# A change to a kernel

A Trainium2 kernel in Tile. Each change is traced through the code before it is run; then its result is given, and at the end why.

## The inputs

From the reference program:

~~~python
D_MODEL = 1024
BATCH = 1
SEQ = 512
DEPTH = 1
DEC_BATCH = 1
DEC_SEQ = 512
PAST_LEN = 128
A_HEADS = 8
A_KV_HEADS = 2
A_HEAD_DIM = 64
WINDOW = 128
BLOCK = 128
B_HEADS = 8
Q_LORA = 256
KV_LORA = 128
QK_NOPE = 64
QK_ROPE = 32
V_HEAD = 64
D_FF = 2816
CONV_W = 3
ROPE_THETA = 10000.0
EPS = 1e-6
NEG_INF = -1e30
A_Q = A_HEADS * A_HEAD_DIM
A_KV = A_KV_HEADS * A_HEAD_DIM
B_QK = QK_NOPE + QK_ROPE
IN_SPLITS = (A_Q, A_Q + A_KV, A_Q + 2 * A_KV, A_Q + 2 * A_KV + Q_LORA, A_Q + 2 * A_KV + Q_LORA + KV_LORA, A_Q + 2 * A_KV + Q_LORA + KV_LORA + QK_ROPE, A_Q + 2 * A_KV + Q_LORA + KV_LORA + QK_ROPE + D_MODEL)
IN_TOTAL = A_Q + 2 * A_KV + Q_LORA + KV_LORA + QK_ROPE + 2 * D_MODEL
kernel_name = 'hybrid_swa_mla_convffn_adaln_encoder'
_drawn_inputs = setup_inputs
def setup_inputs(seed: int = 0) -> dict:
    key = jax.random.key(seed)
    ks = jax.random.split(key, 32)
    f32 = jnp.float32
    def nrm(k, shape, fan_in):
        return jax.random.normal(k, shape, f32) * (fan_in ** -0.5)
    def gain(k, shape):
        return 1.0 + 0.1 * jax.random.normal(k, shape, f32)
    def small(k, shape, scale):
        return scale * jax.random.normal(k, shape, f32)
    L = DEPTH
    return {
        'x_prompt': jax.random.normal(ks[0], (BATCH, SEQ, D_MODEL), f32),
        'x_sample': jax.random.normal(ks[1], (DEC_BATCH, DEC_SEQ, D_MODEL), f32),
        'c_prompt': jax.random.normal(ks[2], (BATCH, D_MODEL), f32),
        'c_sample': jax.random.normal(ks[3], (DEC_BATCH, D_MODEL), f32),
        'w_ada': nrm(ks[4], (L, D_MODEL, 6 * D_MODEL), D_MODEL),
        'b_ada': small(ks[5], (L, 6 * D_MODEL), 0.02),
        'g_attn': gain(ks[6], (L, D_MODEL)),
        'w_in': nrm(ks[7], (L, D_MODEL, IN_TOTAL), D_MODEL),
        'gq_a': gain(ks[8], (L, A_HEAD_DIM)),
        'gk_a': gain(ks[9], (L, A_HEAD_DIM)),
        'sink_a': small(ks[10], (L, A_HEADS), 0.5),
        'g_cq': gain(ks[11], (L, Q_LORA)),
        'w_uq': nrm(ks[12], (L, Q_LORA, B_HEADS * B_QK), Q_LORA),
        'g_ckv': gain(ks[13], (L, KV_LORA)),
        'w_ukv': nrm(ks[14], (L, KV_LORA, B_HEADS * (QK_NOPE + V_HEAD)), KV_LORA),
        'gq_b': gain(ks[15], (L, B_QK)),
        'gk_b': gain(ks[16], (L, B_QK)),
        'w_o_a': nrm(ks[17], (L, A_Q, D_MODEL), A_Q),
        'w_o_b': nrm(ks[18], (L, B_HEADS * V_HEAD, D_MODEL), B_HEADS * V_HEAD),
        'w_out': nrm(ks[19], (L, D_MODEL, D_MODEL), D_MODEL),
        'g_ffn': gain(ks[20], (L, D_MODEL)),
        'w_up': nrm(ks[21], (L, D_MODEL, 2 * D_FF), D_MODEL),
        'conv_w': nrm(ks[22], (L, CONV_W, 2 * D_FF), CONV_W),
        'conv_b': small(ks[23], (L, 2 * D_FF), 0.02),
        'w_down': nrm(ks[24], (L, D_FF, D_MODEL), D_FF),
    }
def setup_inputs(seed=0):
    import zlib
    import numpy as np
    out = dict(_drawn_inputs(seed))
    spreads = {}
    factors = {'g_attn': 3.547,
     'gq_a': 8.0,
     'gk_a': 8.0,
     'sink_a': 8.0,
     'g_cq': 8.0,
     'g_ckv': 3.028,
     'gq_b': 8.0,
     'gk_b': 8.0,
     'conv_b': 4.791}
    for name, (base, spread) in spreads.items():
        noise = np.random.default_rng([zlib.crc32(name.encode()), seed]).standard_normal(out[name].shape)
        drawn = base * np.exp(spread * noise) if base else spread * noise
        out[name] = __import__('jax').numpy.asarray(drawn.astype(out[name].dtype))
    for name, factor in factors.items():
        out[name] = (out[name] * factor).astype(out[name].dtype)
    return out
~~~

## The kernel

This version passes the check below. Parts that the changes do not touch are left out, as marked.

~~~python
from contextlib import ExitStack
import concourse.bass as bass
import concourse.tile as tile
from concourse import mybir
from concourse.masks import make_identity
from concourse._compat import with_exitstack
F32 = mybir.dt.float32
F32R = mybir.dt.float32r
BF16 = mybir.dt.bfloat16
AF = mybir.ActivationFunctionType
ALU = mybir.AluOpType
AX = mybir.AxisListType
PSUM = bass.MemoryType.PSUM
DRAM = bass.MemoryType.DRAM
D = 1024
NB = 2
S = 512
TOK = NB * S
NT = S // 128
KD = D // 128
AH, AKV, AD = 8, 2, 64
QL, KVL = 256, 128
BH, NOPE, ROPE, VH = 8, 64, 32, 64
BQK = NOPE + ROPE
ZA = AH * AD + 2 * AKV * AD
ZB = QL + KVL + ROPE
ZW = ZA + ZB
ZC = ((0, ZB), (ZB, 384), (ZB + 384, 384))
PW = 2 * (BQK + BQK + VH)
GW = 4 * AD + 2 * AD
FF = 2816
NP = FF // 128
EPS = 1e-6
BIG = -1e30
@with_exitstack
def encoder_block(ctx, tc, x, c_t, w_ada0, b_col, w_ada, b_ada, cols, w_z, w_g, gains, tabs, sink,
                  w_uq, w_ukv, w_o, w_out, w_up, conv, w_down, out):
    nc = tc.nc
    V, A, G, PE, SY = nc.vector, nc.scalar, nc.gpsimd, nc.tensor, nc.sync
    const = ctx.enter_context(tc.tile_pool(name="const", bufs=1))
    dram = ctx.enter_context(tc.tile_pool(name="dram", bufs=1, space=DRAM))
    qa_d = dram.tile([TOK, AKV, GW], F32, name="qa_d")
    qb_d = dram.tile([TOK, BH // 2, PW], F32, name="qb_d")
    gate_d = dram.tile([NB, KD, 128, 2, S], F32, name="gate_d")
    o_d = dram.tile([NB, 8, 128, S], F32, name="o_d")
    g_d = dram.tile([NB, NP, 128, S], F32, name="g_d")
    x1_d = dram.tile([TOK, D], F32, name="x1_d")
    gt_d = dram.tile([2, NB, D], F32, name="gt_d")
    ident = const.tile([128, 128], F32, name="ident")
    make_identity(nc, ident)
    colt = const.tile([128, 16], F32, name="colt")
    SY.dma_start(colt, cols)
    mod = const.tile([128, 48, NB], F32, name="mod")
    a1 = const.tile([128, KD, NB], F32, name="a1")
    a2 = const.tile([128, KD, NB], F32, name="a2")
    gcol = const.tile([128, 2], F32, name="gcol")
    V.memset(gcol, 1.0)
    SY.dma_start(gcol[0:NOPE, 0:1], gains[2 * AD:2 * AD + NOPE].unsqueeze(1))
    SY.dma_start(gcol[0:NOPE, 1:2], gains[2 * AD + BQK:2 * AD + BQK + NOPE].unsqueeze(1))
    def split_pool(hi, lo, raw):
        G.tensor_scalar(out=hi, in0=raw, scalar1=1.0, scalar2=0.0, op0=ALU.mult, op1=ALU.add)
        G.tensor_sub(lo, raw, hi.bitcast(F32))
    def split_fast(hi, lo, raw):
        A.copy(hi, raw)
        V.tensor_sub(lo, raw, hi.bitcast(F32))
    def mm3(ps, lh, ll, rh, rl, first, last):
        PE.matmul(ps, lhsT=lh, rhs=rh, start=first, stop=False)
        PE.matmul(ps, lhsT=lh, rhs=rl, start=False, stop=False)
        PE.matmul(ps, lhsT=ll, rhs=rh, start=False, stop=last)
    def rsqrt(pool, a, width):
        y = pool.tile([128, 16], F32, name="rsq_y", bufs=2)[:, :width]
        u = pool.tile([128, 16], F32, name="rsq_u", bufs=2)[:, :width]
        A.activation(y, a, AF.Sqrt)
        V.reciprocal(y, y)
        V.tensor_mul(u, a, y)
        V.tensor_mul(u, u, y)
        V.tensor_scalar(out=u, in0=u, scalar1=-0.5, scalar2=1.5, op0=ALU.mult, op1=ALU.add)
        V.tensor_mul(a, y, u)
    def mean_eps(a, ss, n):
        V.tensor_scalar(out=a, in0=ss, scalar1=1.0 / n, scalar2=EPS, op0=ALU.mult, op1=ALU.add)
    def bcast(ap, dim, shape):
        return ap.unsqueeze(dim).broadcast_to(shape)
    def modulated(pool, pst, xts, b, a, sh, h_hi, h_lo, k):
        ps = pst.tile([128, S], F32, name="pst")
        for j in range(NT):
            PE.transpose(ps[:, j * 128:(j + 1) * 128], xts[j](k), ident)
        tmp = pool.tile([128, S], F32, name="tmp", bufs=2)
        A.activation(tmp, ps, AF.Identity, scale=a[:, k, b:b + 1], bias=mod[:, sh + k, b:b + 1])
        V.tensor_copy(h_hi[:, k, :], tmp)
        V.tensor_sub(h_lo[:, k, :], tmp, h_hi[:, k, :].bitcast(F32))
    hp = ctx.enter_context(tc.tile_pool(name="hp", bufs=4))
    def hblk(name, shape=None, dt=F32R):
        return hp.tile(shape or [128, KD, S], dt, name=name, tag="h")
# ... lines 94 to 97 left out
    with ExitStack() as st:
        zp = st.enter_context(tc.tile_pool(name="zp", bufs=1))
        psz = st.enter_context(tc.tile_pool(name="psz", bufs=2, space=PSUM))
        psa = st.enter_context(tc.tile_pool(name="psa", bufs=1, space=PSUM))
        c_in = zp.tile([128, KD, NB], F32, name="c_in")
        SY.dma_start(c_in, c_t)
        c_s = zp.tile([128, KD, 32], F32, name="c_s")
        G.memset(c_s, 0.0)
        A.activation(c_s[:, :, 0:NB], c_in, AF.Silu)
        bcol = zp.tile([128, 2 * KD], F32, name="bcol")
        SY.dma_start(bcol, b_col)
        def ada():
            for part in range(2):
                br = zp.tile([128, 512], F32, name="br")
                SY.dma_start(br, b_ada[part])
                ps = psa.tile([128, 512], F32, name="psa")
                for k in range(KD):
                    w = zp.tile([128, KD, 4, 64], F32, name="w_ada", bufs=3).rearrange("p a b c -> p (a b c)")
                    SY.dma_start(w, w_ada[part, k])
                    for j in range(4):
                        PE.matmul(ps[32 * j:32 * j + 32, :], lhsT=c_s[:, k, :], rhs=w[:, 512 * j:512 * (j + 1)],
                                  start=k == 0, stop=k == KD - 1)
                    yield
                row = br
                V.tensor_add(row, ps, br)
                pt = psa.tile([128, 512], F32, name="psa")
# ... lines 124 to 132 left out
            for b in range(NB):
                V.scalar_tensor_tensor(out=a2[:, :, b], in0=mod[:, 32:32 + KD, b], scalar=1.0,
                                       in1=colt[:, KD:2 * KD], op0=ALU.add, op1=ALU.mult)
        def table(tc_, ts_, off, dim, g0):
            SY.dma_start(tc_, tabs[:, off:off + dim].rearrange("(i p) d -> p i d", p=128))
            SY.dma_start(ts_, tabs[:, off + dim:off + 2 * dim].rearrange("(i p) d -> p i d", p=128))
            g = zp.tile([128, dim], F32, name="g_tab", bufs=2)
            SY.dma_start(g, gains[g0:g0 + dim].partition_broadcast(128))
            h = dim // 2
            V.tensor_mul(tc_, tc_, bcast(g, 1, [128, NT, dim]))
            V.tensor_mul(ts_[:, :, 0:h], ts_[:, :, 0:h], bcast(g[:, h:dim], 1, [128, NT, h]))
            V.tensor_mul(ts_[:, :, h:dim], ts_[:, :, h:dim], bcast(g[:, 0:h], 1, [128, NT, h]))
        urs = st.enter_context(ExitStack())
        ur = urs.enter_context(tc.tile_pool(name="ur", bufs=1, side="right"))
        tcb = ur.tile([128, NT, 2, ROPE], F32, name="tcb")
        tsb = ur.tile([128, NT, 2, ROPE], F32, name="tsb")
        for m in range(2):
            table(tcb[:, :, m], tsb[:, :, m], 2 * AD, ROPE, 2 * AD + m * BQK + NOPE)
        tca = zp.tile([128, NT, 2, AD], F32, name="tca")
        tsa = zp.tile([128, NT, 2, AD], F32, name="tsa")
        for m in range(2):
            table(tca[:, :, m], tsa[:, :, m], 0, AD, (1 - m) * AD)
        gbc = ur.tile([128, QL + KVL], F32, name="gbc")
        SY.dma_start(gbc, gains[2 * AD + 2 * BQK:2 * AD + 2 * BQK + QL + KVL].partition_broadcast(128))
        uq = ur.tile([128, 2, 2, BH * BQK], F32R, name="uq")
        ukv = ur.tile([128, 2, BH * 128], F32R, name="ukv")
        def weights(c0, cw, k0=0, n=KD):
            tiles = []
            for k in range(k0, k0 + n, 2):
                raw = zp.tile([128, 2, ZB], F32, name="wz_raw", bufs=2)
                SY.dma_start(raw[:, :, :cw], w_z[:, k:k + 2, c0:c0 + cw])
                for j in range(2):
                    w = zp.tile([128, 2, ZB], F32R, name="wz", bufs=10)
                    split_pool(w[:, 0, :cw], w[:, 1, :cw], raw[:, j, :cw])
                    tiles.append(w)
            return tiles
        with ExitStack() as s0:
            wk = s0.enter_context(tc.tile_pool(name="t0", bufs=1, side="right"))
            pst = s0.enter_context(tc.tile_pool(name="pst", bufs=3, space=PSUM))
            pz2 = s0.enter_context(tc.tile_pool(name="pz2", bufs=2, space=PSUM))
            xn = [None] * (2 * NT)
            def norm(t):
                xt = wk.tile([128, D], F32, name="xt", bufs=2 * NT)
                SY.dma_start(xt, x[t * 128:(t + 1) * 128, :])
                ss = wk.tile([128, 2], F32, name="ss", bufs=4)
                for q in range(2):
                    junk = wk.tile([128, S], F32, name="tmp", bufs=2)
                    A.activation(junk, xt[:, q * S:(q + 1) * S], AF.Square, accum_out=ss[:, q:q + 1])
                r = wk.tile([128, 1], F32, name="r", bufs=4)
                V.tensor_add(r, ss[:, 0:1], ss[:, 1:2])
                mean_eps(r, r, D)
                rsqrt(wk, r, 1)
                V.tensor_scalar(out=xt, in0=xt, scalar1=r, scalar2=None, op0=ALU.mult)
                xn[t] = lambda k, xt=xt: xt[:, k * 128:(k + 1) * 128]
            for t in range(NT):
                norm(t)
            tiles = []
            acc = [(psz if t < 2 else pz2).tile([128, 512], F32, name="psz" if t < 2 else "pz2") for t in range(NT)]
            cw = ZC[0][1]
            for k in range(KD):
                w = zp.tile([128, KD, 4, 64], F32, name="w_ada", bufs=3)
# ... lines 194 to 198 left out
                ps = psa.tile([128, 64], F32, name="psa")
# ... lines 200 to 203 left out
                row = wk.tile([128, 64], F32, name="row0", bufs=2)
                V.tensor_copy(row, ps)
                pt = psa.tile([64, 128], F32, name="psa")
# ... lines 207 to 212 left out
                V.scalar_tensor_tensor(out=a1[:, k, :], in0=mod[:, KD + k, :], scalar=1.0,
                                       in1=colt[:, k:k + 1].broadcast_to([128, NB]), op0=ALU.add, op1=ALU.mult)
                modulated(wk, pst, xn[:NT], 0, a1, 0, h_hi[0], h_lo[0], k)
                for t in range(NT):
# ... lines 217 to 221 left out
            for k in range(4):
                rw = zp.tile([128, 2, ZB], F32, name="wz_raw", bufs=2).rearrange("p a n -> p (a n)")
# ... lines 224 to 231 left out
            for t in range(NT):
                zo = zp.tile([128, ZB], F32, name="zo", bufs=4)
                A.copy(zo[:, :cw], acc[t][:, :cw])
                zfirst.append(zo)
        with ExitStack() as s0:
            bst = s0.enter_context(ExitStack())
            wk = bst.enter_context(tc.tile_pool(name="prepb", bufs=1))
            ppr = bst.enter_context(tc.tile_pool(name="ppr", bufs=1, space=PSUM))
            ppq = bst.enter_context(tc.tile_pool(name="ppq", bufs=2, space=PSUM))
            def rope(eng, out_, src, tc_, ts_, shape, dim, nm, bufs=1):
                h = dim // 2
                ix = (slice(None),) * (len(shape) - 1)
                t1 = wk.tile(shape, F32, name=f"t1{nm}", tag="t1" if dim == AD else "t1" + nm, bufs=bufs)
                t2 = wk.tile(shape, F32, name=f"t2{nm}", tag="t2" if dim == AD else "t2" + nm, bufs=bufs)
                eng.tensor_mul(t1, src, tc_)
                eng.tensor_mul(t2[ix + (slice(0, h),)], src[ix + (slice(h, dim),)], ts_[ix + (slice(0, h),)])
                eng.tensor_mul(t2[ix + (slice(h, dim),)], src[ix + (slice(0, h),)], ts_[ix + (slice(h, dim),)])
                eng.tensor_add(out_, t1, t2)
            def z_tile(t, tiles, cw):
                b, i = divmod(t, NT)
                sl = slice(i * 128, (i + 1) * 128)
                ps = psz.tile([128, 512], F32, name="psz")
                for k in range(KD):
                    mm3(ps[:, :cw], h_hi[b][:, k, sl], h_lo[b][:, k, sl], tiles[k][:, 0, :cw], tiles[k][:, 1, :cw],
                        k == 0, k == KD - 1)
                zo = zp.tile([128, ZB], F32, name="zo", bufs=4)
                A.copy(zo[:, :cw], ps[:, :cw])
                return zo
            def prep_b(t, zt):
                i = t % NT
                ss = wk.tile([128, 3], F32, name="ssb", bufs=3)
                for j, (c0, c1) in enumerate(((0, QL), (QL, QL + KVL), (QL + KVL, ZB))):
                    jc = wk.tile([128, QL], F32, name="jc", tag="t1", bufs=1)
                    A.activation(jc[:, :c1 - c0], zt[:, c0:c1], AF.Square, accum_out=ss[:, j:j + 1])
                rc = wk.tile([128, 2], F32, name="rc", bufs=2)
# ... lines 267 to 269 left out
                cn = wk.tile([128, QL + KVL], F32, name="cn", bufs=2)
# ... lines 271 to 273 left out
                kr = wk.tile([128, ROPE], F32, name="kr", bufs=3)
                rope(G, kr, zt[:, QL + KVL:ZB], tcb[:, i, 1], tsb[:, i, 1], [128, ROPE], ROPE, "kr")
                pt = ppr.tile([128, 3, 128], F32, name="ppr")
                for j in range(3):
                    PE.transpose(pt[:, j, :], cn[:, j * 128:(j + 1) * 128], ident)
                ct = wk.tile([128, 2, 3, 128], F32R, name="ct", bufs=2)
                A.copy(ct[:, 0], pt)
                V.tensor_sub(ct[:, 1], pt, ct[:, 0].bitcast(F32))
                yield
                pq = ppq.tile([128, 2, 512], F32, name="ppq")
                HW_ = BH * BQK // 2
                for hf in range(2):
                    for k in range(2):
                        cs = slice(hf * HW_, (hf + 1) * HW_)
                        mm3(pq[:, hf, :HW_], ct[:, 0, k], ct[:, 1, k], uq[:, 0, k, cs], uq[:, 1, k, cs], k == 0, k == 1)
                pk = ppq.tile([128, 2, 512], F32, name="ppq")
                for hf in range(2):
                    cs = slice(hf * 512, (hf + 1) * 512)
                    mm3(pk[:, hf], ct[:, 0, 2], ct[:, 1, 2], ukv[:, 0, cs], ukv[:, 1, cs], True, True)
                qf = wk.tile([128, BH, BQK], F32, name="qf", bufs=2)
                kf = wk.tile([128, BH, BQK], F32, name="kf", bufs=2)
                vf = wk.tile([128, BH, VH], F32, name="vf", bufs=2)
# ... lines 296 to 300 left out
                sb = wk.tile([128, 2, BH], F32, name="sb", bufs=2)
                sq = wk.tile([128, BH, BQK], F32, name="sq", bufs=2)
                A.activation(sq, qf, AF.Square)
                V.reduce_sum(sb[:, 0], sq, axis=AX.X)
                sk_ = wk.tile([128, BH, BQK], F32, name="sq", bufs=2)[:, :, 0:NOPE]
                A.activation(sk_, kf[:, :, 0:NOPE], AF.Square)
                V.reduce_sum(sb[:, 1], sk_, axis=AX.X)
                V.tensor_scalar(out=sb[:, 1], in0=sb[:, 1], scalar1=ss[:, 2:3], scalar2=None, op0=ALU.add)
                sbf = sb.rearrange("p a h -> p (a h)")
                mean_eps(sbf, sbf, BQK)
                rsqrt(wk, sbf, 2 * BH)
                V.tensor_scalar(out=sb[:, 0], in0=sb[:, 0], scalar1=BQK ** -0.5, scalar2=None, op0=ALU.mult)
                shr = [128, BH, ROPE]
                qr = qf[:, :, NOPE:BQK]
# ... lines 315 to 321 left out
            def prep_a(t, zt, part):
                i = t % NT
                n = 6 if part else 4
                zh = zt[:, :n * AD].rearrange("p (h d) -> p h d", d=AD)
                sqv = wk.tile([128, 6, AD], F32, name="sq", bufs=2)[:, :n]
                A.activation(sqv, zh, AF.Square)
                rs = wk.tile([128, 6], F32, name="rs", bufs=2)
                V.reduce_sum(rs[:, :n], sqv, axis=AX.X)
                mean_eps(rs[:, :n], rs[:, :n], AD)
                rsqrt(wk, rs[:, :n], n)
                q0 = 0 if part else 2
                V.tensor_scalar(out=rs[:, q0:n], in0=rs[:, q0:n], scalar1=AD ** -0.5, scalar2=None, op0=ALU.mult)
                oa = wk.tile([128, 6, AD], F32, name="oa", bufs=2)
                if part:
                    sh = [128, 6, AD]
                    rope(V, oa, zh, bcast(tca[:, i, 1], 1, sh), bcast(tsa[:, i, 1], 1, sh), sh, AD, "a")
                else:
                    sh = [128, 2, 2, AD]
                    two = lambda a: a.rearrange("p (m h) d -> p m h d", m=2)
# ... lines 341 to 344 left out
                if part:
                    SY.dma_start(rows[:, 0, 2 * AD:4 * AD], fl(oa[:, 0:2]))
                    SY.dma_start(rows[:, 1, 0:4 * AD], fl(oa[:, 2:6]))
                else:
                    SY.dma_start(rows[:, 0, 0:2 * AD], fl(oa[:, 2:4]))
                    SY.dma_start(rows[:, :, 4 * AD:5 * AD], oa[:, 0:2])
                    SY.dma_start(rows[:, :, 5 * AD:6 * AD], zt[:, 4 * AD:6 * AD].rearrange("p (h d) -> p h d", d=AD))
            pend = None
            for t in range(2 * NT):
                it = prep_b(t, zfirst[t] if t < NT else z_tile(t, tiles, ZC[0][1]))
                next(it)
                for _ in pend or ():
# ... lines 357 to 362 left out
            wk = s0.enter_context(tc.tile_pool(name="prepa", bufs=1))
# ... lines 364 to 371 left out
    mp = ctx.enter_context(tc.tile_pool(name="mp", bufs=1))
    def mblk(name, tag, shape=None, dt=F32R):
        return mp.tile(shape or [128, KD, S], dt, name=name, tag=tag, bufs=2)
    with ExitStack() as st:
        gw = st.enter_context(tc.tile_pool(name="gw", bufs=1, side="right"))
        wk = st.enter_context(tc.tile_pool(name="wka", bufs=1))
        pps = st.enter_context(tc.tile_pool(name="pps", bufs=2, space=PSUM))
        ppt = st.enter_context(tc.tile_pool(name="ppt", bufs=2, space=PSUM))
        ppo = st.enter_context(tc.tile_pool(name="ppo", bufs=2, space=PSUM))
        psg = st.enter_context(tc.tile_pool(name="psg", bufs=2, space=PSUM))
        def gates():
            def load(f):
                w = gw.tile([128, 2, 2, KD, 128], F32R, name=f"wg{f % 2}")
                for m in range(2):
                    raw = gw.tile([128, KD, 128], F32, name="wg_raw", bufs=2)
                    SY.dma_start(raw, w_g[f, :, m])
                    for k in range(0, KD, 4):
                        split_pool(w[:, 0, m, k:k + 4], w[:, 1, m, k:k + 4], raw[:, k:k + 4])
                return w
            w_next = load(0)
            for f in range(KD):
                w = w_next
                for q in range(4):
# ... lines 395 to 397 left out
                    ps = psg.tile([128, S], F32, name="psg")
                    for k in range(KD):
                        for n, (wl, hl) in enumerate(((0, h_hi), (0, h_lo), (1, h_hi))):
                            PE.matmul(ps, lhsT=w[:, wl, m, k, :], rhs=hl[b][:, k, :],
                                      start=k == 0 and n == 0, stop=k == KD - 1 and n == 2)
                            yield
                    go = gw.tile([128, S], F32, name="go", bufs=2)
                    A.copy(go, ps)
                    SY.dma_start(gate_d[b, f, :, m], go)
        def softmax(ps, n, plen):
            nm = wk.tile([128, 1], F32, name="nm", bufs=6)
            V.tensor_reduce(nm, ps[:, :n], op=ALU.max, axis=AX.X, negate=True)
            p = wk.tile([128, 513], F32, name="p", bufs=4)
            l = wk.tile([128, 1], F32, name="l", bufs=6)
            A.activation(p[:, :n], ps[:, :n], AF.Exp, bias=nm, accum_out=l)
            V.reciprocal(l, l)
            G.tensor_scalar(out=p[:, :plen], in0=p[:, :plen], scalar1=l, scalar2=1.0, op0=ALU.mult, op1=ALU.mult)
            return p
        def transposed(p, plen, dst_hi, dst_lo):
            pt = ppt.tile([128, 512], F32, name="ppt")
            for j in range(plen // 128):
                PE.transpose(pt[:, j * 128:(j + 1) * 128], p[:, j * 128:(j + 1) * 128], ident)
            ptv = pt[:, :plen].rearrange("p (j q) -> p j q", q=128)
            A.copy(dst_hi, ptv)
            V.tensor_sub(dst_lo, ptv, dst_hi.bitcast(F32))
        def gather_out(po, o, r):
            s = wk.tile([128, S], F32, name="osum", bufs=1)
            A.copy(s[r:r + 64, :], po[64:128, :])
            V.tensor_add(o[r:r + 64, :], po[0:64, :], s[r:r + 64, :])
        def evac(ps, rows, col, hi, lo):
            A.activation(hi, ps, AF.Identity, scale=gcol[0:rows, col:col + 1])
            V.scalar_tensor_tensor(out=lo, in0=ps, scalar=gcol[0:rows, col:col + 1], in1=hi.bitcast(F32),
                                   op0=ALU.mult, op1=ALU.subtract)
        class PairB:
            units = [(h, i) for h in range(2) for i in range(NT)]
            prep_from = 2
            def __init__(self, b, g):
                self.b, self.g, self.p = b, g, {}
            def prep(self):
                ld = wk.tile([128, NT, PW], F32, name="ldb", tag="ld", bufs=1)
                SY.dma_start(ld, qb_d[self.b * S:(self.b + 1) * S, self.g].rearrange("(i p) n -> p i n", p=128))
                self.vs = wk.tile([128, NT, 2, 2, VH], F32R, name="vsb", tag="s4", bufs=2)
                vv = ld[:, :, 4 * BQK:PW].rearrange("p i (h d) -> p i h d", h=2)
                A.copy(self.vs[:, :, :, 0, :], vv)
                V.tensor_sub(self.vs[:, :, :, 1, :], vv, self.vs[:, :, :, 0, :].bitcast(F32))
                self.qk = mblk("qk", "st", [128, 2, 4, S])
                for h in range(2):
                    for m in range(2):
                        pt = ppt.tile([128, 512], F32, name="ppt")
                        c0 = (2 * m + h) * BQK
                        for i in range(NT):
                            PE.transpose(pt[0:BQK, i * 128:(i + 1) * 128], ld[:, i, c0:c0 + BQK], ident)
                        evac(pt[0:BQK, :], BQK, m, self.qk[0:BQK, h, 2 * m, :], self.qk[0:BQK, h, 2 * m + 1, :])
                        yield
            def scores(self, u):
                h, i = u
                sl = slice(i * 128, (i + 1) * 128)
                q = self.qk[0:BQK, h]
                ps = pps.tile([128, 512], F32, name="pps")
                mm3(ps, q[:, 0, sl], q[:, 1, sl], q[:, 2, :], q[:, 3, :], True, True)
                return softmax(ps, S, S)
            def spread(self, u, pn):
                h, i = u
                if i == 0:
                    self.p[h] = mblk("p", "pt", [128, 2, NT, S])
                sl = slice(i * 128, (i + 1) * 128)
                transposed(pn, S, self.p[h][:, 0, :, sl], self.p[h][:, 1, :, sl])
                return h if i == NT - 1 else None
            def values(self, h):
                po = ppo.tile([128, S], F32, name="ppo")
                for j in range(NT):
                    for m in range(2):
                        PE.matmul(po, lhsT=self.vs[:, j, h].rearrange("p d e -> p (d e)"), rhs=self.p[h][:, m, j, :],
                                  start=j == 0 and m == 0, stop=j == NT - 1 and m == 1)
                if h == 0:
                    self.o = wk.tile([128, S], F32, name="o", bufs=2)
                gather_out(po, self.o, 64 * h)
                if h:
                    SY.dma_start(o_d[self.b, 4 + self.g], self.o)
        mask = wk.tile([128, 2, 128], F32, name="mask")
        G.memset(mask, 0.0)
        for j in range(2):
            n = 1 - 2 * j
            G.affine_select(out=mask[:, j], in_=mask[:, j], compare_op=ALU.is_ge, fill=BIG, base=0,
                            pattern=[[n, 128]], channel_multiplier=-n)
        sk = wk.tile([128, AH], F32, name="sk")
        SY.dma_start(sk, sink.partition_broadcast(128))
        HG = AH // AKV
        class GroupA:
            units = [(h, i) for h in range(HG) for i in range(NT)]
            prep_from = 5
            def __init__(self, b, g):
                self.b, self.g, self.p = b, g, {}
            def prep(self):
                ld = wk.tile([128, NT, GW], F32, name="lda", tag="ld", bufs=1)
                SY.dma_start(ld, qa_d[self.b * S:(self.b + 1) * S, self.g].rearrange("(i p) n -> p i n", p=128))
                ldh = ld.rearrange("p i (h d) -> p i h d", d=AD)
                blk = mblk("sta", "st", [128, 8 * S])
                self.qs = blk[:, 0:4 * S].rearrange("p (h n) -> p h n", h=HG)
                self.ks = blk[:, 4 * S:6 * S].rearrange("p (h n) -> p h n", h=2)
                self.vs = blk[:, 6 * S:7 * S].rearrange("p (i m d) -> p i m d", i=NT, m=2)
                kr, vz = ldh[:, :, HG, :], ldh[:, :, HG + 1, :]
                A.copy(self.vs[:, :, 0, :], vz)
                V.tensor_sub(self.vs[:, :, 1, :], vz, self.vs[:, :, 0, :].bitcast(F32))
                k2 = wk.tile([128, NT, 2, 2, AD], F32R, name="k2", tag="s4", bufs=2)
                for d in range(2):
                    A.copy(k2[:, :, 0, d, :], kr)
                for d in range(2):
                    V.tensor_sub(k2[:, :, 1, d, :], kr, k2[:, :, 0, 0, :].bitcast(F32))
                yield
                def stack(src, dst):
                    pt = ppt.tile([128, 512], F32, name="ppt")
                    for i in range(NT):
                        PE.transpose(pt[:, i * 128:(i + 1) * 128], src[:, i].rearrange("p d e -> p (d e)").bitcast(F32), ident)
                    A.copy(dst, pt)
                for w in range(2):
                    stack(k2[:, :, w], self.ks[:, w, :])
                yield
                for h0 in range(0, HG, 2):
                    q2 = wk.tile([128, NT, 2, 2, AD], F32R, name="q2", tag="s4", bufs=2)
                    A.copy(q2[:, :, :, 0, :], ldh[:, :, h0:h0 + 2, :])
                    V.tensor_sub(q2[:, :, :, 1, :], ldh[:, :, h0:h0 + 2, :], q2[:, :, :, 0, :].bitcast(F32))
                    yield
                    for h in range(2):
                        stack(q2[:, :, h], self.qs[:, h0 + h, :])
                        yield
            def scores(self, u):
                h, i = u
                k0, k1 = max(i - 1, 0), min(i + 2, NT)
                n = (k1 - k0) * 128
                ps = pps.tile([128, 512], F32, name="pps")
                ql = self.qs[:, h, i * 128:(i + 1) * 128]
                for m in range(2):
                    PE.matmul(ps[:, :n], lhsT=ql, rhs=self.ks[:, m, k0 * 128:k1 * 128], start=m == 0, stop=m == 1)
                m0, m1 = int(i == 0), int(i < NT - 1)
                edge = ps[:, :n].rearrange("p (j k) -> p j k", k=128)[:, 0 if i > 0 else 1:k1 - k0:2, :]
                V.tensor_add(edge, edge, mask[:, m0:m1 + 1, :])
                V.tensor_copy(ps[:, n:n + 1], sk[:, self.g * HG + h:self.g * HG + h + 1])
                return softmax(ps, n + 1, n)
            def spread(self, u, pn):
                h, i = u
                if i == 0:
                    self.p[h] = mblk("pa", "pt", [128, 2, NT, 3, 128])
                k0, k1 = max(i - 1, 0), min(i + 2, NT)
                f = [self.p[h][:, m].rearrange("p j s q -> p (j s) q") for m in range(2)]
                c0, c1 = k0 * 3 + i - k0 + 1, (k1 - 1) * 3 + i - k1 + 2
                transposed(pn, (k1 - k0) * 128, f[0][:, c0:c1 + 1:2, :], f[1][:, c0:c1 + 1:2, :])
                return h if i == NT - 1 else None
            def values(self, h):
                po = ppo.tile([128, S], F32, name="ppo")
                c = 0
                for j in (0, 3, 1, 2):
                    i0, i1 = max(j - 1, 0), min(j + 2, NT)
                    for m in range(2):
                        PE.matmul(po[:, i0 * 128:i1 * 128], lhsT=self.vs[:, j].rearrange("p m d -> p (m d)"),
# ... lines 553 to 555 left out
                if h % 2 == 0:
                    self.o = wk.tile([128, S], F32, name="o", bufs=2)
                gather_out(po, self.o, 64 * (h % 2))
                if h % 2:
                    SY.dma_start(o_d[self.b, (self.g * HG + h) // 2], self.o)
        blocks = [PairB(b, g) for b in range(NB) for g in range(BH // 2)] + [GroupA(b, g) for b in range(NB) for g in range(AKV)]
        gate = gates()
        def fill(n):
            for _ in range(n):
                next(gate, None)
        for _ in blocks[0].prep():
            fill(8)
        LAG = 3
        scored, heads = [], []
        nxt = iter(())
        todo = [(blk, u, n == 0) for blk in blocks for n, u in enumerate(blk.units)]
        for n in range(len(todo) + LAG + 2):
            if n < len(todo):
                blk, u, first = todo[n]
                if first:
                    for _ in nxt:
                        pass
                    bi, since = blocks.index(blk), 0
                    nxt = blocks[bi + 1].prep() if bi + 1 < len(blocks) else iter(())
                scored.append((blk, u, blk.scores(u)))
            fill(5)
            for blk_, h in heads:
                blk_.values(h)
            heads = []
            if scored and (n >= LAG):
                blk_, u_, p_ = scored.pop(0)
                h = blk_.spread(u_, p_)
                if h is not None:
                    heads.append((blk_, h))
            if n < len(todo):
                if since >= blk.prep_from:
                    next(nxt, None)
                since += 1
        for _ in gate:
            pass
    wp = ctx.enter_context(tc.tile_pool(name="wp", bufs=1, side="right"))
    pm = ctx.enter_context(tc.tile_pool(name="pm", bufs=8, space=PSUM))
    def bank(name):
        return pm.tile([128, 512], F32, name=name, tag="bank")
    def wraw(src):
        r = wp.tile([128, 512], F32, name="wraw", bufs=6)
        SY.dma_start(r, src)
        return r
    def wtile():
        return wp.tile([128, 2, 512], F32R, name="wt", bufs=8)
    HD = D // 2
    def w_half(hf):
        ws = []
        for k in range(KD):
            raw = wraw(w_out[k * 128:(k + 1) * 128, hf * HD:(hf + 1) * HD])
            w = wtile()
            (split_fast if hf else split_pool)(w[:, 0], w[:, 1], raw)
            ws.append(w)
        return ws
    m_hi, m_lo = [], []
    with ExitStack() as s0:
        wk = s0.enter_context(tc.tile_pool(name="wko", bufs=2))
        ob = []
        raws = [mblk("o_raw0", "st", dt=F32), hblk("o_raw1", dt=F32)]
        for b in range(NB):
            SY.dma_start(raws[b], o_d[b].rearrange("q p n -> p q n"))
            o = [mblk(f"o{b}{q}", "st" if b else "pt") for q in range(2)]
            for q in range(8):
                split_fast(o[0][:, q, :], o[1][:, q, :], raws[b][:, q, :])
            ob.append(o)
        for b in range(NB):
            m_hi.append(hblk(f"m_hi{b}"))
            m_lo.append(hblk(f"m_lo{b}"))
        def w_branch(f):
            raw = wk.tile([128, 2, 4, 128], F32, name="wo_raw", bufs=1)
            w = wk.tile([128, 2, 2, 4, 128], F32R, name="wo")
            SY.dma_start(raw, w_o[f])
            for m in range(2):
                split_pool(w[:, 0, m], w[:, 1, m], raw[:, m])
            return w
        def branches(f, b, w):
            gt = wk.tile([128, 2, S], F32, name="gt", bufs=2)
            SY.dma_start(gt, gate_d[b, f])
            A.activation(gt, gt, AF.Sigmoid)
            for m in range(2):
                ps = bank("psy")
                for k in range(4):
                    mm3(ps, w[:, 0, m, k, :], w[:, 1, m, k, :], ob[b][0][:, 4 * m + k, :], ob[b][1][:, 4 * m + k, :],
                        k == 0, k == 3)
                V.tensor_mul(gt[:, m, :], ps, gt[:, m, :])
            V.tensor_add(gt[:, 0, :], gt[:, 0, :], gt[:, 1, :])
            split_fast(m_hi[b][:, f, :], m_lo[b][:, f, :], gt[:, 0, :])
        for f in range(0, KD, 2):
            wo = [w_branch(f), w_branch(f + 1)]
            for b in range(NB):
                for q in range(2):
                    branches(f + q, b, wo[q])
    HB = {}
    def hop(name, i):
        return HB[name][:, :, i, :]
    with ExitStack() as s0:
        wk = s0.enter_context(tc.tile_pool(name="wkx", bufs=1))
        def tmp(tag):
            return wk.tile([128, S], F32, name=f"tmp_{tag}", bufs={"cc": 6, "sf": 4}.get(tag, 2))
        x1 = [mblk("x1_0", "st", [128, NT, D], F32), mblk("x1_1", "pt", [128, NT, D], F32)]
        ss = wk.tile([128, 2 * NT, 2], F32, name="ss2")
        def modulated_block(b, k, i0, n, dst):
            ps = bank("pst")[:, :n * 128]
            for j in range(n):
                PE.transpose(ps[:, j * 128:(j + 1) * 128], x1[b][:, i0 + j, k * 128:(k + 1) * 128], ident)
            A.activation(dst, ps, AF.Identity, scale=a2[:, k, b:b + 1], bias=mod[:, 24 + k, b:b + 1])
        def put(name, i, sl, src):
            split_fast(hop(name, i)[:, 0, sl], hop(name, i)[:, 1, sl], src)
        def project(b, i, hf, gtb):
            t = b * NT + i
            cs = slice(hf * HD, (hf + 1) * HD)
            sl = slice(i * 128, (i + 1) * 128)
            xv = x1[b][:, i, cs]
            SY.dma_start(xv, x[t * 128:(t + 1) * 128, cs])
            ps = bank("psx")
            for k in range(KD):
                mm3(ps, m_hi[b][:, k, sl], m_lo[b][:, k, sl], ws[k][:, 0], ws[k][:, 1], k == 0, k == KD - 1)
            y = tmp("u1")
            V.tensor_mul(y, ps, gtb)
            xo = y if hf else xv
            V.tensor_add(xo, y, xv)
            SY.dma_start(x1_d[t * 128:(t + 1) * 128, cs], xo)
            A.activation(tmp("u1"), xo, AF.Square, accum_out=ss[:, t, hf:hf + 1])
            if hf:
                r = wk.tile([128, 1], F32, name="r2", bufs=4)
                V.tensor_add(r, ss[:, t, 0:1], ss[:, t, 1:2])
                mean_eps(r, r, D)
                rsqrt(wk, r, 1)
                V.tensor_scalar(out=x1[b][:, i, 0:HD], in0=x1[b][:, i, 0:HD], scalar1=r, scalar2=None, op0=ALU.mult)
                V.tensor_scalar(out=xv, in0=xo, scalar1=r, scalar2=None, op0=ALU.mult)
        sh4 = [128, 2, 4, S]
        t4f = []
        def project_half(hf, order, between):
            for b in order:
                gtb = tmp("u0")
                SY.dma_start(gtb, gt_d[0, b, hf * HD:(hf + 1) * HD].partition_broadcast(128))
                for i in range(NT):
                    project(b, i, hf, gtb)
                    between(b, i)
        def second_sequence(q0, q1):
            for q in range(q0, q1):
                e = HB["e"][:, :, q, :]
                for m in range(2):
                    modulated_block(1, 4 * m + q, 0, NT, e[:, m])
                t3 = tmp("cc")
                V.tensor_sub(t3, e[:, 1], e[:, 0])
                put("e2", q, slice(0, S), e[:, 1])
                put("t3", q, slice(0, S), t3)
        def first_sequence(i):
            sl = slice(i * 128, (i + 2) * 128)
            for q in range(4):
                h = tmp("cc").rearrange("p (m n) -> p m n", m=2)
                e = HB["e"][:, :, q, sl]
                for m in range(2):
                    modulated_block(0, 4 * m + q, i, 2, h[:, m])
                    put("h2" if m else "h1", q, sl, h[:, m])
                V.tensor_sub(e[:, 0], e[:, 0], h[:, 0])
                V.tensor_sub(e[:, 1], e[:, 1], e[:, 0])
                V.tensor_sub(t4f[q][:, sl], h[:, 1], e[:, 1])
        def differences(q0, q1):
            for q in range(q0, q1):
                for nm, src in (("t2", HB["e"][:, 1, q, :]), ("t1", HB["e"][:, 0, q, :]), ("t4", t4f[q])):
                    put(nm, q, slice(0, S), src)
# ... lines 724 to 727 left out
                HB["e"] = mblk("e", "st", sh4, F32)
                HB["e2"], HB["t3"] = hblk("e2", sh4), hblk("t3", sh4)
                second_sequence(0, 2)
            elif i == 1:
                second_sequence(2, 4)
                HB["h1"], HB["h2"] = mblk("h1", "pt", sh4), mblk("h2", "pt", sh4)
                t4f.extend(tmp("sf") for _ in range(4))
            elif i == 2:
                first_sequence(0)
        ws = w_half(0)
        project_half(0, (0, 1), lambda b, i: None)
        ws = w_half(1)
        project_half(1, (1, 0), operands)
        cw = wk.tile([128, 2 * NP, 4], F32, name="cw")
        SY.dma_start(cw, conv)
        def split_w(raw, lo_eng):
            w = wtile()
            A.copy(w[:, 0], raw)
            lo_eng.tensor_sub(w[:, 1], raw, w[:, 0].bitcast(F32))
            return w.rearrange("p a (k n) -> p a k n", k=4)
        def weights_first(c):
            for q in range(2):
                yield split_w(wraw(w_up[c, 0, q]), G)
        def weights_rest(c, raws=None):
            a1, a2 = raws or (wraw(w_up[c, 0, 0]), wraw(w_up[c, 0, 1]))
# ... lines 753 to 755 left out
            G.tensor_sub(sf[1], sf[0], a1)
            yield split_w(sf[1], V)
            yield split_w(sf[0], V)
            G.tensor_sub(sf[2], a1, g1)
            yield split_w(sf[2], V)
            G.tensor_sub(sf[3], a2, sf[1])
            yield split_w(sf[3], V)
            yield split_w(g2, G)
        def weights_all(c):
            raws = (wraw(w_up[c, 0, 0]), wraw(w_up[c, 0, 1]))
            for r in raws:
                yield split_w(r, G)
            yield from weights_rest(c, raws)
        def product(ps, w, name, add=False, sl=slice(0, S)):
            for i in range(4):
                h = hop(name, i)
                for n, (wl, hl) in enumerate(((0, 0), (0, 1), (1, 0))):
                    PE.matmul(ps[:, sl], lhsT=w[:, wl, i], rhs=h[:, hl, sl], start=not add and i == 0 and n == 0,
                              stop=i == 3 and n == 2, skip_group_check=add)
        def copied(ps):
            c = tmp("cc")
            A.copy(c, ps)
            return c
        def conv1(c, m, src):
            cc = c + m * NP
            u = tmp(f"u{m}")
            A.activation(u, src, AF.Identity, scale=cw[:, cc, 1:2], bias=cw[:, cc, 3:4])
            V.scalar_tensor_tensor(out=u[:, 1:S], in0=src[:, 0:S - 1], scalar=cw[:, cc, 0:1], in1=u[:, 1:S],
                                   op0=ALU.mult, op1=ALU.add)
            V.scalar_tensor_tensor(out=u[:, 0:S - 1], in0=src[:, 1:S], scalar=cw[:, cc, 2:3], in1=u[:, 0:S - 1],
                                   op0=ALU.mult, op1=ALU.add)
            return u
        def gated(c, b, ua, ug):
            A.activation(ug, ug, AF.Silu)
            V.tensor_mul(ua, ua, ug)
            SY.dma_start(g_d[b, c], ua)
        def first_products(w, banks, sl=slice(0, S)):
            for i, name in enumerate(("h1", "h2")):
                product(banks[i], w[i], name, sl.start > 0, sl)
        def first_value(banks):
            p1 = copied(banks[0])
            V.tensor_add(p1, p1, banks[1])
            return banks[0], p1
        def first(w):
            w, banks = [next(w), next(w)], (bank("px"), bank("pz"))
            first_products(w, banks)
            return first_value(banks)
        def rest(c, w, px, val0):
            product(px, next(w), "t2", True)
            u2 = copied(px)
            py = bank("py")
            product(py, next(w), "t1")
            p5 = copied(py)
            product(px, next(w), "t3", True)
            u3 = copied(px)
            ua = conv1(c, 0, val0)
            product(py, next(w), "e2", True)
            V.tensor_add(p5, p5, u3)
            V.tensor_add(u2, u2, py)
            product(px, next(w), "t4", True)
            gated(c, 0, ua, conv1(c, 1, px))
            gated(c, 1, conv1(c, 0, u2), conv1(c, 1, p5))
        EARLY, HALVES = 4, 2
# ... lines 819 to 832 left out
        for c in range(NP):
            if c < EARLY:
                rest(c, weights_rest(c), *started[c])
            else:
                w = weights_all(c)
                rest(c, w, *first(w))
    with ExitStack() as s0:
        wk = s0.enter_context(tc.tile_pool(name="wke", bufs=2))
        slots = ("pt", "h", "st", "h")
        n = 0
        LATE = 3
        for b in range(NB):
            gt = wk.tile([128, D], F32, name="gtf")
# ... lines 846 to 848 left out
            def products(i, k0, k1):
                for k in range(k0, k1):
                    w, g = steps[k]
                    for hf in range(2):
                        cs = slice(hf * 512, (hf + 1) * 512)
                        sl = slice(i * 128, (i + 1) * 128)
                        mm3(pss[i][hf], g[:, 0, sl], g[:, 1, sl], w[:, 0, cs], w[:, 1, cs], k == 0, k == NP - 1)
            for k in range(NP):
                tag = slots[n % 4]
                n += 1
                blk = hblk("wd", [128, 8 * S]) if tag == "h" else mblk("wd", tag, [128, 8 * S])
                w = blk[:, 0:4 * S].rearrange("p (a n) -> p a n", a=2)
                g = blk[:, 4 * S:6 * S].rearrange("p (a n) -> p a n", a=2)
                split_fast(g[:, 0], g[:, 1], wraw(g_d[b, k]))
                for hf in range(2):
                    cs = slice(hf * 512, (hf + 1) * 512)
                    (split_pool if hf else split_fast)(w[:, 0, cs], w[:, 1, cs], wraw(w_down[k * 128:(k + 1) * 128, cs]))
                steps.append((w, g))
                if k < NP - LATE:
                    for i in range(NT):
                        products(i, k, k + 1)
            for i in range(NT):
                t = b * NT + i
                products(i, NP - LATE, NP)
                xt = wk.tile([128, D], F32, name="xe", bufs=3)
                SY.dma_start(xt, x1_d[t * 128:(t + 1) * 128, :])
                for hf in range(2):
                    cs = slice(hf * 512, (hf + 1) * 512)
                    y = wk.tile([128, 512], F32, name="ye", bufs=2)
                    V.tensor_mul(y, pss[i][hf], gt[:, cs])
                    V.tensor_add(xt[:, cs], xt[:, cs], y)
                SY.dma_start(out[t * 128:(t + 1) * 128, :], xt)
# ... lines 881 to 903 left out
    def rope(dim):
        inv = np.float32(1.0) / (np.float32(10000.0) ** (np.arange(0, dim, 2, dtype=np.float32) / np.float32(dim)))
        ang = np.arange(S, dtype=np.float32)[:, None] * inv[None, :].astype(np.float32)
        co, si = np.cos(ang).astype(np.float32), np.sin(ang).astype(np.float32)
        return [co, co, -si, si]
# ... lines 909 to 912 left out
    w_o = np.stack([f("w_o_a"), f("w_o_b")], 0)
# ... lines 914 to 921 left out
def kernel(**inputs):
# ... lines 923 to 928 left out
    for name, a in _layout(inputs).items():
        arrays[f"in_{name}_dram"] = a
        args.append(nc.dram_tensor(f"in_{name}_dram", a.shape, _mybir.dt.from_np(a.dtype), kind="ExternalInput").ap())
    args.append(nc.dram_tensor("out_0_dram", (TOK, D), F32, kind="ExternalOutput").ap())
# ... lines 933 to 938 left out
~~~

## The check

Each version is built for the chip and then run in the instruction-level simulator with its race detector on. The run must end, and the outputs must be finite and agree with the reference within bounds. A version can fail by a data race, a semaphore race, a deadlock, NaN or inf, wrong values, a read of memory that it has not written, or a refusal by the build. The simulator fills memory that was never written with NaN and refuses most reads of bytes that still belong to an earlier tile. Tile gives a tile its slot at its first write; tiles of one tag take their slots in the order in which the code first writes them, while other ready work may be reordered; a deadlock over slots is found when the kernel is built. The race detector takes semaphore waits and drains, with what follows from them, as order. Queue order serves between TensorE's matmuls and transposes, except in the row-tile case below; on another engine it does not order a compute instruction's write after an earlier compute instruction's read, whatever the distance. It also counts as data races, when nothing orders them, two engines on one PSUM bank and 32-partition quadrant, reads included; two matmuls from different row tiles of one tiling mode into one bank and quadrant; and two Pool instructions in which different Q7 cores both read or both write the same 16 partitions, the cores being counted from each operand's start partition. A wait on an engine's compute instruction covers its earlier compute instructions. Most reads of SBUF or PSUM bytes last written under another tensor's name are refused, padding included.

## Change 1, to the kernel above

~~~diff
--- before.py
+++ after.py
@@ -577,6 +577,7 @@
                         pass
                     bi, since = blocks.index(blk), 0
                     nxt = blocks[bi + 1].prep() if bi + 1 < len(blocks) else iter(())
+                    prep_from = blk.prep_from if blk.__class__ is blocks[min(bi + 1, len(blocks) - 1)].__class__ else 0
                 scored.append((blk, u, blk.scores(u)))
             fill(5)
             for blk_, h in heads:
@@ -588,7 +589,7 @@
                 if h is not None:
                     heads.append((blk_, h))
             if n < len(todo):
-                if since >= blk.prep_from:
+                if since >= prep_from:
                     next(nxt, None)
                 since += 1
         for _ in gate:
~~~

### Trace

1. Hunk 1 computes a local `prep_from` when a block's first unit is met. It is `blk.prep_from` if the next block has the same class, and 0 otherwise; the `min` makes the last block compare with itself. Hunk 2 tests `since >= prep_from` in place of `since >= blk.prep_from`. No tile, shape or operand changes. What moves is the time at which `prep()` of the next block writes its tiles: tags `ld`, `st`, `s4` and `ppt`.

2. Which blocks are affected? `blocks` holds eight `PairB` (0 to 7), then four `GroupA` (8 to 11). Each PairB has 8 units, so block 7 owns n = 56..63. Classes differ only at 7 -> 8. For blocks 0..6 the value stays 2, and for 8..11 it stays 5 (the last has an empty iterator). `since` and `prep_from` are both set at n = 0, so neither is unbound. Only the prep of block 8 moves: its first `next` goes from n = 58 to n = 56.

3. The trips around 56, with LAG = 3, so trip n spreads unit n-3:
 - n = 56: `for _ in nxt: pass` drains prep 7; scores of unit 56; spread of unit 53 (block 6, h=1, i=1); then prep 8 runs to its first yield.
 - n = 57: spread of unit 54; then prep 8 runs to its second yield.
 - n = 58: spread of unit 55 (h=1, i=3), which returns h=1; then prep 8 goes on with `q2`.
 - n = 59: `blk_.values(h)` for block 6, h=1.

4. First part of prep 8 at n = 56. Tag `ld`, bufs=1: `lda` replaces block 7's `ldb`, whose readers were all written by the drain just before; this closes. Tag `st`, bufs=2: `sta` comes after qk 6 and qk 7. Qk 6 is last read by the scores of unit 55, at n = 55, so its release depends on nothing later; this closes too.

5. Tag `s4`, bufs=2: the order is vsb 6, vsb 7, then `k2`. Is either slot free at n = 56? Vsb 7 is read by block 7's values, which are later still. Vsb 6 is one tile for both heads and is read by `lhsT=self.vs[:, j, h]` in `values` of h=1, at n = 59. So the first write of `k2`, `A.copy(k2[:, :, 0, d, :], kr)`, waits for matmuls written three trips later. That alone is not a cycle, since other ready work may pass it. The old schedule also had such a wait: k2 at n = 58, values at n = 59. The question is whether those matmuls need something behind `k2`.

6. What values(6, h=1) needs: `rhs=self.p[h][:, m, j, :]` for all j, and each reads all 512 columns. The columns of i = 3 are written by `transposed` in the spread of unit 55. That spread allocates `pt = ppt.tile(...)`, tag `ppt`, bufs=2, at n = 58.

7. What stands before it in `ppt`? At n = 57 prep 8 passes its first yield and runs `for w in range(2): stack(k2[:, :, w], self.ks[:, w, :])`. Each `stack` takes a `ppt` tile, whose first write is `PE.transpose(pt[...], src[:, i]...)`, a read of `k2`. The `ppt` order is therefore: spread 53, spread 54, stack w=0, stack w=1, spread 55. First writes of one tag keep this order, so spread 55's tile cannot be first written before both stack tiles are. With two slots, it also needs one that they leave.

8. Closing the chain: stack w=0 waits for `k2`; `k2` waits for the release of vsb 6; that waits for values(6, h=1); those wait for p[1] from spread 55; spread 55's `ppt` tile waits behind the stacks. This is a cycle. The semaphores that Tile generates only express these waits and cannot break it.

9. Test against the passing schedule, to see whether the cycle is peculiar to the change. With 2, the first `next` falls at n = 58, after spread 55 in that trip, and the stacks fall at n = 59, after `values`. The `ppt` order is then spread 55 before the stacks, and `k2` waits for values that wait for nothing behind it. For PairB -> PairB at since = 2, the first evac tile of prep also follows spread 55. No cycle arises there.

10. Remaining places. `q2` with tag `s4` can take the slot of `k2` after the stacks, with no added demand on vsb 7. Block 8's eight yields fit trips 56..63. `pt`, `p`, `pps` and `ppo` keep their order, and no space grows. `gates` is partly left out, but it uses `gw` and `psg` only in its printed lines.

11. Weighing: the cycle of step 8 involves slots, first-write order and reads of tiles written before them alone, so it holds for every schedule and should be met while the kernel is built, before any value is computed. No data race or stale read competes with it. The forecast is a deadlock over `s4` and `ppt` at the 7 -> 8 transition.

Verdict before the run: it deadlocks (chance of passing: 4 in 100).

### Result

The version deadlocked.

~~~text
DeadlockException: Deadlock detected!
Tile lda_5144 (needed by I-5145, InstDMACopy from kernel.py::493) is waiting for a slot of tag 'ld' of pool 'wka' (bufs=1); all of that tag's slots are held by lda_4741.
Tile k2_4746 (needed by I-4747, InstTensorCopy from kernel.py::504) is waiting for a slot of tag 's4' of pool 'wka' (bufs=2); all of that tag's slots are held by vsb_4272, vsb_4522.
Tile p_4818 (needed by I-4820, InstActivation from kernel.py::412) is waiting for a slot of tag 'p' (without tag= or offset=, a tile's tag is its name) of pool 'wka' (bufs=4); all of that tag's slots are held by p_4670, p_4707, p_4757, p_4792.
Tile pps_4888 (needed by I-4889, InstMatmult from kernel.py::67) is waiting for a slot of tag 'pps' (without tag= or offset=, a tile's tag is its name) of pool 'pps' (bufs=2); all of that tag's slots are held by pps_4812, pps_4855.
Tile wt_8014 (needed by I-8015, InstTensorCopy from kernel.py::64) is waiting for a slot of tag 'wt' (without tag= or offset=, a tile's tag is its name) of pool 'wp' (bufs=8); all of that tag's slots are held by wt_7714, wt_7719, wt_7724, wt_7729, wt_7734, wt_7739, wt_7744, wt_7749.
Tile wraw_8042 (needed by I-8043, InstDMACopy from kernel.py::603) is waiting for a slot of tag 'wraw' (without tag= or offset=, a tile's tag is its name) of pool 'wp' (bufs=6); all of that tag's slots are held by wraw_8012, wraw_8017, wraw_8022, wraw_8027, wraw_8032, wraw_8037.
If the tiles on a line above must be live at the same time, raise bufs= for their tag or give some of them another tag.
  line 934, in kernel: with _tile.TileContext(nc) as tc:
~~~

## Trying a fix

Step 8 found this cycle. The message shows `k2_4746` waiting in tag `s4` (bufs=2), both slots held by `vsb_4272` and `vsb_4522`, the tiles of blocks 6 and 7. The fault is a threshold of 0; the stacks must be written after spread 55.

~~~diff
--- before.py
+++ after.py
@@ -590,5 +590,5 @@
                     heads.append((blk_, h))
             if n < len(todo):
-                if since >= prep_from:
+                if since >= max(prep_from, 1):
                     next(nxt, None)
                 since += 1
~~~

With at least 1, `k2` is written at n = 57 and the stacks at n = 58, after spread 55 of that trip. `values` at n = 59 then needs nothing behind `k2`, so vsb 6 is released. Prep 8 still starts one trip earlier than originally. Seven steps fit n = 57..63 and the drain at n = 64 does the last stack. Each `q2` waits only for earlier stacks; no space grows. The remaining risk is an unforeseen wait over `ppt`, which looks small. Chance of passing: 94 in 100.

The patched version passed the check.

The run confirms that `k2` may be written before `values`, so long as the stacks follow spread 55; the patched version was not run on a chip. The patch cures the fault and adds no wait. It gives up one of the two trips that the change gained for prep 8. Changing the 0 of hunk 1 to 1 would give the same schedule. An extra `yield` before the stacks might keep 0, but no run tested it.

## Why change 1 failed

The deciding rule is the check's: tiles of one tag are first written in the order in which the code writes them. It makes spread 55's `ppt` tile wait behind stacks that cannot start. The message names no `ppt` tile, so that link is read from the code. Before the change, prep 8 started after spread 55 in trip 58, and this protected the same lines.

On a chip. The build stops while the instructions are being ordered, so no program exists and nothing reaches a chip.

The trace in hindsight. Steps 5 to 8 decided it and hold. The message shows the `s4` half. The `ppt` link of step 7 is not printed there, but the patched version bears it out: `k2` is still written before `values`, only the stacks now follow spread 55, and it passes.

Step 3, "`for _ in nxt: pass` drains prep 7", is false: prep 7 has four yields, takes its first `next` at trip 50 and is finished by the fifth at trip 54, so the loop at trip 56 finds nothing. Step 4 repeats this with "written by the drain just before"; the last transposes from `ldb` were written at trip 53.

Step 9, "the first evac tile of prep also follows spread 55", has the wrong unit: prep 7 starts at trip 50, after spread 47.

No deciding step rests on left-out lines; `PairB.values` is printed whole.

To carry over. When a change starts a generator of tile work earlier, list for each shared tag the new order of first writes against the steps that release the slot it waits for. A tile that waits for a release must not stand, through a second tag, ahead of work which that release needs.
